# A change to a kernel

A Trainium2 kernel in raw Bass. Each change is traced through the code before it is run; then its result is given, and at the end why.

## The inputs

From the reference program:

~~~python
D_MODEL = 1024
BATCH = 1
SEQ = 256
DEPTH = 2
CHUNK = 64
Q_BLOCK = 128
EPS = 1e-6
SB_HEAD_DIM = 64
SB_WIDTH = D_MODEL // 2
SB_HEADS = SB_WIDTH // SB_HEAD_DIM
CONV_WIDTH = D_MODEL // 2
CONV_KERNEL = 31
EVEN_IN = 3 * SB_WIDTH + 2 * CONV_WIDTH
EVEN_MIX = SB_WIDTH + CONV_WIDTH
DIFF_HEAD_DIM = 64
DIFF_HEADS = D_MODEL // (2 * DIFF_HEAD_DIM)
DIFF_V_DIM = 2 * DIFF_HEAD_DIM
DIFF_QK_WIDTH = DIFF_HEADS * 2 * DIFF_HEAD_DIM
ODD_IN = 2 * DIFF_QK_WIDTH + DIFF_HEADS * DIFF_V_DIM
ODD_MIX = DIFF_HEADS * DIFF_V_DIM
ALIBI_MAX_EXP = 8.0
N_GROUPS = 4
EXPERTS_PER_GROUP = 8
N_EXPERTS = N_GROUPS * EXPERTS_PER_GROUP
TOP_K = 2
D_EXPERT = D_MODEL // 2
MOE_BLOCK = 256
N_EVEN = (DEPTH + 1) // 2
N_ODD = DEPTH // 2
kernel_name = "hybrid_stickbreak_conformer_diffattn_hmoe"
~~~

The reference program's inputs, by name, type and shape:

~~~text
x: float32 [1, 256, 1024]
c: float32 [1, 1024]
w_ada: float32 [2, 1024, 6144]
b_ada: float32 [2, 6144]
mix_norm_g: float32 [2, 1024]
ffn_norm_g: float32 [2, 1024]
even_w_in: float32 [1, 1024, 2560]
conv_b_glu: float32 [1, 1024]
conv_dw: float32 [1, 31, 512]
conv_dw_b: float32 [1, 512]
conv_ln_g: float32 [1, 512]
conv_ln_b: float32 [1, 512]
even_w_out: float32 [1, 1024, 1024]
odd_w_in: float32 [1, 1024, 3072]
qk_norm_q: float32 [1, 64]
qk_norm_k: float32 [1, 64]
lambda_q1: float32 [1, 64]
lambda_k1: float32 [1, 64]
lambda_q2: float32 [1, 64]
lambda_k2: float32 [1, 64]
diff_sub_g: float32 [1, 128]
odd_w_out: float32 [1, 1024, 1024]
moe_w_group: float32 [2, 1024, 4]
moe_b_group: float32 [2, 4]
moe_w_router: float32 [2, 1024, 32]
moe_b_router: float32 [2, 32]
moe_w_gate: float32 [2, 32, 1024, 512]
moe_w_up: float32 [2, 32, 1024, 512]
moe_w_down: float32 [2, 32, 512, 1024]
~~~

## The kernel

This version passes the check below. Parts that the changes do not touch are left out, as marked.

~~~python
import math
from contextlib import ExitStack
import concourse.bass as bass
from concourse import mybir
P = 128
F32 = mybir.dt.float32
BF16 = mybir.dt.bfloat16
I32 = mybir.dt.int32
U32 = mybir.dt.uint32
ALU = mybir.AluOpType
ACT = mybir.ActivationFunctionType
AX = mybir.AxisListType
# ... lines 13 to 16 left out
SIGMOID_FLOOR = -43.0
def build_trunk(nc, x, c, w_ada, b_ada, mix_norm_g, ffn_norm_g, even_w_in, conv_b_glu, conv_dw, conv_dw_b,
# ... lines 19 to 21 left out
    _, S, D = x.shape
    TB = S // P
    KD = D // P
    TAPS, CONV = conv_dw.shape[1:]
    CB = CONV // P
    PAD = TAPS - 1
    HD = 64
    NPAIR = (even_w_in.shape[2] - 2 * CONV) // 3 // P
# ... lines 30 to 43 left out
    HALF = 512
# ... lines 45 to 49 left out
    with ctx:
# ... lines 51 to 56 left out
        HT = sb("h_or_mix_T", [P, KD, S])
        GATE = sb("gate_rows", [P, 2, D])
        PART = sb("ada_partials", [P, 4, 256])
        SHIFT = sb("shift", [P, 4, KD])
        SCALE = sb("scale", [P, 4, KD])
# ... lines 62 to 68 left out
        BEFORE = sb("before", [P, P], BF16)
# ... lines 70 to 75 left out
        CV1 = sb("conv_taps", [P, TAPS * CB])
        CV2 = sb("small_cols", [P, 32])
        EPSC = CV2[:, 31:32]
# ... lines 79 to 116 left out
        CSQ = part_of(3072, CB, S)
        CACC = part_of(4288, CB, S)
        SPe = part_of(5312, 2, 2, 3 * P)
        PRe = part_of(6848, 2, 2, 3 * P)
        RSTD = part_of(8384, S)
# ... lines 122 to 151 left out
        PS = ctx.enter_context(nc.psum_tensor("psum", [P, 8, 512], F32))
# ... lines 153 to 170 left out
        ada_copied = sem("ada_copied")
        ada_joined = sem("ada_joined")
        ada_ready = sem("ada_ready")
# ... lines 174 to 186 left out
        fail_sum_in = sem("fail_sum_in")
        fails_masked = sem("fails_masked")
        logs_ready = sem("logs_ready")
        logs_min = sem("logs_min")
        probs_exp = sem("probs_exp")
        probs_masked = sem("probs_masked")
        pv_done = sem("pv_done")
        heads_out = sem("heads_out")
        conv_done = sem("conv_done")
        conv_mean = sem("conv_mean")
        conv_centred = sem("conv_centred")
        conv_squared = sem("conv_squared")
        conv_var = sem("conv_var")
        conv_rstd = sem("conv_rstd")
        conv_floor = sem("conv_floor")
        conv_exp = sem("conv_exp")
        conv_out = sem("conv_out")
# ... lines 204 to 268 left out
        def copies_by(n):
            return COPIED.index(n) + 1
# ... lines 271 to 283 left out
        SPOT = ([slab[2] for slab in head_slabs] + list(TURNS[0]) * (6 * EP // RING)
                + [slab[2] for slab in mid_slabs] + list(TURNS[1]) * (6 * EP // RING))
# ... lines 286 to 291 left out
        def slab_index(kind, arg):
            for n, s in enumerate(head_slabs):
                if s[:2] == (kind, arg):
                    return n
            for n, s in enumerate(mid_slabs):
                if s[:2] == (kind, arg):
# ... lines 298 to 304 stand in the diff
        out_srcs = {"even_out": even_w_out[0].rearrange("(k p) n -> p k n", p=P),
                    "odd_out": odd_w_out[0].rearrange("(k p) n -> p k n", p=P)}
        gate_src = moe_w_gate.rearrange("l e (p k) f -> l p e (k f)", k=KD)
        up_src = moe_w_up.rearrange("l e (p k) f -> l p e (k f)", k=KD)
        down_src = moe_w_down.rearrange("l e (p k) n -> l p e (k n)", k=KF)
        def wide(n, cols=1024):
            return place(n)[:, 0:KD * cols].rearrange("p (k n) -> p k n", k=KD)
        def pair_slab(n):
            return place(n).rearrange("p (e n) -> p e n", e=2)
        def quarter(n, half):
            return place(n)[:, half * WIDE * QUARTER:(half + 1) * WIDE * QUARTER].rearrange("p (e n) -> p e n", e=WIDE)
# ... lines 316 to 334 left out
        def _(sp):
            def load_fixed(n, kind, arg):
                if kind == "ada":
                    src = ada_src[arg // 6, :, :, (arg % 6) * D:(arg % 6 + 1) * D]
                    dst = wide(n)
                elif kind in ("even_in", "odd_in"):
# ... lines 341 to 343 left out
                    dst = wide(n, cols)
                else:
                    src, dst = out_srcs[kind], wide(n)
# ... lines 347 to 350 left out
            def load_unit(L, k, half, quad):
                n = MOE0[L] + k
                src = (gate_src, up_src, down_src)[k % 6 // 2]
                sp.dma_start(pair_slab(n)[:, half:half + 1, :],
                             src[L, :, bass.ds(quad * WIDE + (k % 2 * 2 + half), 1), :]).then_inc(
                    (slab_in, rest_in)[half][SPOT[n]], 16)
            def load_quarter(L, k, half):
                n = MOE0[L] + k
                at = (2 * (k % 2) + half) * QUARTER
                src, quad = (gate_src, 0) if k < 2 else (down_src, EP - 1)
                sp.dma_start(quarter(n, half), src[L, :, quad * WIDE:(quad + 1) * WIDE, at:at + QUARTER]).then_inc(
                    (slab_in, rest_in)[half][SPOT[n]], 16)
            def load_experts(L):
                for k in range(RING):
# ... lines 365 to 368 left out
                    for half in range(2):
                        if k < 2:
                            load_quarter(L, k, half)
                        else:
                            load_unit(L, k, half, 0)
                for k in range(2):
                    for half in range(2):
                        if k + half < 2:
                            sp.wait_ge(first_quarters, 3 * L + 2 * k + half + 1)
                        else:
                            sp.wait_ge(gate_done, EP * L + 1)
                        load_unit(L, k + RING, half, 0)
# ... lines 381 to 391 left out
                for k in range(LAST - RING, LAST + 2 - RING):
                    sp.wait_ge(*slab_free(k % 6 // 2, EP * (L + 1)))
                    for half in range(2):
                        load_quarter(L, k + RING, half)
# ... lines 396 to 423 left out
            for u in range(4):
                h, t = divmod(u, 2)
                sp.wait_ge(x_added, 2 * ADDS - 4 + u + 1)
                sp.dma_start(out[0, t * P:(t + 1) * P, h * HALF:(h + 1) * HALF],
                             X[:, t, h * HALF:(h + 1) * HALF]).then_inc(out_stored, 16)
            sp.wait_ge(out_stored, 16 * 4)
        @block.gpsimd
        def _(pool):
            g = nc.gpsimd
            steps = [0]
            def link(ins):
                steps[0] += 1
                ins.then_inc(pool_step, 1)
                pool.wait_ge(pool_step, steps[0])
# ... lines 438 to 440 left out
            link(g.memset(EPSC[:, :], EPS))
# ... lines 442 to 460 left out
            g.tensor_copy(WR[:, :, :, 8:NL], WRE[:, :, :, :]).then_inc(router_packed, 1)
            def keep_past(tile, i, ready, done):
                pool.wait_ge(ready, i + 1)
                for h in range(2):
                    for at in (0, 2 * P):
# ... lines 466 to 477 stand in the diff
                    pool.wait_ge(cols_ready, 4)
                if h >= 2:
                    pool.wait_ge(scores_max, h - 1)
                g.tensor_scalar(BIAS[:, h % 2, :], NDIST[:, :], 2.0 ** (-8.0 * (h + 1) / NH), 0.0,
                                ALU.mult, ALU.add).then_inc(head_bias, 1)
        @block.scalar
        def _(act):
            a = nc.scalar
            steps = [0]
            def link(ins):
                steps[0] += 1
                ins.then_inc(act_step, 1)
                act.wait_ge(act_step, steps[0])
# ... lines 491 to 494 left out
            rows = [(CROW[0:TAPS * CB, 0, :], conv_dw[0].rearrange("t (b c) -> (t b) c", c=P)),
# ... lines 496 to 506 left out
            a.activation(CCOL[:, 1, :], CCOL[:, 1, :], ACT.Exp, scale=-1.0).then_inc(cond_exp, 1)
            def norm_statistics(stage, t):
                if stage:
                    act.wait_ge(x_added, ADDS - 1 + t)
                link(a.activation(XN[:, t, :, :].rearrange("p k q -> p (k q)"), X[:, t, :], ACT.Square,
                                  accum_out=STAT[:, t:t + 1]))
                link(a.activation(STAT[:, 2 + t:3 + t], STAT[:, t:t + 1], ACT.Ln, scale=1.0 / D, bias=EPSC[:, 0:1]))
                a.activation(STAT[:, 2 + t:3 + t], STAT[:, 2 + t:3 + t], ACT.Exp, scale=-0.5).then_inc(norm_stat, 1)
            def mixed_statistics(L, t):
                for h in range(2):
                    act.wait_ge(x_mixed, 4 * L + 2 * t + h + 1)
                    link(a.activation(XN[:, t, 4 * h:4 * h + 4, :].rearrange("p k q -> p (k q)"), X[:, t, h * HALF:(h + 1) * HALF],
                                      ACT.Square, scale=D ** -0.5, accum_out=STAT[:, 4 * (1 - h) + t:4 * (1 - h) + t + 1]))
                    if h == 0:
                        link(a.activation(STAT[:, 4 + t:5 + t], STAT[:, 4 + t:5 + t], ACT.Identity, bias=EPSC[:, 0:1]))
                link(a.activation(STAT[:, 2 + t:3 + t], STAT[:, t:t + 1], ACT.Ln, scale=1.0, bias=STAT[:, 4 + t:5 + t]))
                a.activation(STAT[:, 2 + t:3 + t], STAT[:, 2 + t:3 + t], ACT.Exp, scale=-0.5).then_inc(norm_stat, 1)
            def take_turned(stage, t):
                act.wait_ge(xn_turned, 4 * stage + 2 * t + 2)
                bank = turned_banks(stage, t)[1]
                a.copy(HT[:, KD // 2:KD, t * P:(t + 1) * P], PS[:, bank, :].rearrange("p (k q) -> p k q", q=P)).then_inc(h_act, 1)
            def modulate(stage, t):
                act.wait_ge(ada_ready, 3 * stage + 2)
                act.wait_ge(xn_turned, 4 * stage + 2 * t + 2)
                bank = turned_banks(stage, t)[1]
                for k in range(KD // 2, KD):
                    ins = a.activation(HT[:, k, t * P:(t + 1) * P], PS[:, bank, (k % 4) * P:(k % 4 + 1) * P], ACT.Identity,
                                       scale=SCALE[:, stage, k:k + 1], bias=SHIFT[:, stage, k:k + 1])
                ins.then_inc(h_act, 1)
            def copy_partials(n):
                act.wait_ge(ada_summed, sums_by(n))
                a.copy(PART[:, PART_SLOT[n], :], PS[:, ADA_BANK[n], 0:256]).then_inc(ada_copied, 1)
# ... lines 539 to 565 left out
            def sigmoid(t, done):
                link(a.activation(t, t, ACT.Exp, scale=-1.0))
                link(a.activation(t, t, ACT.Ln, bias=1.0))
                a.activation(t, t, ACT.Exp, scale=-1.0).then_inc(done, 1)
            act.wait_ge(glu_out, 8)
            sigmoid(CACC[:, :, :], glu_exp)
            for u in range(8, 18):
                take_projection(u)
            def soft_logs(i):
                act.wait_ge(z_ready, i + 1)
                if i >= 2:
                    act.wait_ge(logs_ready, i - 1)
                b = 2 * (i % 2)
                v = SPe[:, i % 2, :, :]
                link(a.activation(v, PS[:, b:b + 2, 0:3 * P], ACT.Abs))
                link(a.activation(v, v, ACT.Exp, scale=-1.0))
                a.activation(v, v, ACT.Ln, bias=1.0).then_inc(softlog, 1)
# ... lines 583 to 613 stand in the diff
                take_turned(stage, 0)
                mixed_statistics(L, 1)
                take_turned(stage, 1)
                if L == 0:
                    act.dma_start(GATE[:, 0, :], b_ada[1, 2 * D:3 * D].partition_broadcast(P)).then_inc(gate_bias_in, 16)
                act.wait_ge(group_top, L + 1)
                for t in range(TB):
                    a.activation(RT[:, 8 + 2 * t:10 + 2 * t, :].rearrange("p a b -> p (a b)")[:, 0:NG],
                                 GL8[:, t, 0:NG], ACT.Exp, bias=RT[:, 0, t:t + 1],
                                 accum_out=RT[:, 1, t:t + 1]).then_inc(group_exp, 1)
                act.wait_ge(expert_top, L + 1)
                a.activation(RT[:, 5, :], RT[:, 4, :], ACT.Exp).then_inc(expert_exp, 1)
                copy_partials(6 * L + 5)
                def spread(count, buf):
                    act.wait_ge(gathered, count * 2)
                    for k in range(KD // 2, KD):
                        a.activation(XT[:, buf, k, :], PS[:, 2 + k // 4, (k % 4) * P:(k % 4 + 1) * P], ACT.Identity,
                                     scale=SCALE[:, stage, k:k + 1], bias=SHIFT[:, stage, k:k + 1]).then_inc(xt_act, 1)
                spread((EP + 1) * L + 1, 0)
                a.preload_act_table_set("exp_and_others")
                with act.Fori(0, EP // UNROLL) as i:
                    for j in range(UNROLL):
                        n = i * UNROLL + (EP * L + j)
                        act.wait_ge(gate_done, n + 1)
                        a.activation(TH[:, :], PS[:, 0, :], ACT.Tanh, scale=0.5).then_inc(tanh_done, 1)
# ... lines 639 to 646 left out
                with act.If(count > SLOT):
                    with act.Fori(0, EP2 * ROUNDS) as step:
                        act.wait_ge(m["gate"], step + 1)
                        a.activation(TH[:, :], PS[:, 0, :], ACT.Tanh, scale=0.5).then_inc(m["tanh"], 1)
# ... lines 651 to 661 left out
            def exps(h):
                act.wait_ge(scores_max, h + 1)
                for cc in range(2):
                    for t in range(TB):
                        v = SCo[:, h % 2, cc, t * P:(1 + 2 * t) * P]
                        k = 2 * cc + t
                        ins = a.activation(v, v, ACT.Exp, bias=STo[:, h % 2, 4 + k:5 + k], accum_out=STo[:, h % 2, 8 + k:9 + k])
                        ins.then_inc(scores_exp, 1)
            act.wait_ge(lam_sum, 1)
            a.activation(LAM[:, 2:4], LAM[:, 0:2], ACT.Exp).then_inc(lam_exp, 1)
            for u in range(20):
                if u < 18:
                    act.wait_ge(proj_done, 18 + u + 1)
                if u < 16:
                    if u >= 2:
                        act.wait_ge(qk_mean, u - 1)
                    a.activation(SQo[u % 2][:, :], PS[:, u % 4, 0:S], ACT.Square).then_inc(qk_squared, 1)
                if 1 <= u <= 16:
# ... lines 680 to 683 left out
                    link(a.activation(RSo[w % 2][:, :], PS[:, 4 + w % 2, 0:S], ACT.Ln, scale=1.0 / HD, bias=EPSC[:, 0:1]))
                    a.activation(RSo[w % 2][:, :], RSo[w % 2][:, :], ACT.Exp, scale=-0.5).then_inc(qk_rstd, 1)
# ... lines 686 to 688 left out
                if u >= 16:
                    v = u - 16
                    a.copy(Vo[:, v // 2, (v % 2) * HALF:(v % 2 + 1) * HALF], PS[:, 6 + u % 2, :]).then_inc(v_out, 1)
            def out_rstd(h):
# ... lines 693 to 695 left out
                link(a.activation(RSo[0][:, :], PS[:, 7, 0:S], ACT.Ln, scale=1.0 / P, bias=EPSC[:, 0:1]))
                a.activation(RSo[0][:, :], RSo[0][:, :], ACT.Exp, scale=-0.5).then_inc(o_rstd, 1)
            for h in range(NH):
# ... lines 699 to 704 left out
                if h == 0:
                    copy_partials(fills1[h])
                act.wait_ge(o_done, h + 1)
                a.activation(SQo[0][:, :], PS[:, 3, 0:S], ACT.Square).then_inc(o_squared, 1)
# ... lines 709 to 711 left out
        def _(dve):
            v = nc.vector
            steps = [0]
            def link(ins):
                steps[0] += 1
                ins.then_inc(dve_step, 1)
                dve.wait_ge(dve_step, steps[0])
            dve.wait_ge(cond_in, 16)
            v.tensor_scalar(CCOL[:, 1, :], CCOL[:, 0, :], SIGMOID_FLOOR, None, ALU.max).then_inc(cond_negated, 1)
# ... lines 721 to 725 left out
            def take_modulation(n):
                L, j = divmod(n, 6)
                st = 2 * L + j // 3
                if j % 3 < 2:
                    if n in COPIED:
                        dve.wait_ge(ada_copied, copies_by(n))
                        sums, picked = PART[:, PART_SLOT[n], :], PART[:, 0, :].rearrange("p (k q) -> p k q", k=KD)
                    else:
                        dve.wait_ge(ada_summed, sums_by(n))
                        sums, picked = PS[:, ADA_BANK[n], 0:256], PICK
                    link(v.tensor_tensor(picked.rearrange("p k q -> p q k"), sums.rearrange("p (q k) -> p q k", k=KD),
                                         OWN[:, :].unsqueeze(2).broadcast_to([P, 32, KD]), ALU.mult))
                    link(v.tensor_reduce((SHIFT, SCALE)[j % 3][:, st, :], picked, AX.X, ALU.add))
                if j in (0, 3):
                    v.tensor_tensor(SHIFT[:, st, :], SHIFT[:, st, :], BADA[:, n, :], ALU.add).then_inc(ada_ready, 1)
                elif j in (1, 4):
                    link(v.tensor_tensor(SCALE[:, st, :], SCALE[:, st, :], BADA[:, n, :], ALU.add))
                    v.scalar_tensor_tensor(out=SCALE[:, st, :], in0=SCALE[:, st, :], scalar=1.0, in1=GAIN[:, st, :],
                                           op0=ALU.add, op1=ALU.mult).then_inc(ada_ready, 1)
                else:
                    dve.wait_ge(ada_joined, n // 3 + 1)
                    row = GATE[:, j // 3, :]
                    if L == 0:
                        dve.wait_ge(vectors_in, 16 * N_VECTORS)
                    else:
                        dve.wait_ge(gate_bias_in, 32)
                    link(v.tensor_tensor(row[:, 0:HALF], PS[:, 6, :], row[:, 0:HALF], ALU.add))
                    v.tensor_tensor(row[:, HALF:D], PS[:, ADA_BANK[n], :], row[:, HALF:D], ALU.add).then_inc(ada_ready, 1)
# ... lines 754 to 757 left out
            def modulate(stage, t):
                dve.wait_ge(ada_ready, 3 * stage + 2)
                dve.wait_ge(xn_turned, 4 * stage + 2 * t + 1)
                bank = turned_banks(stage, t)[0]
                for k in range(KD // 2):
                    ins = v.tensor_scalar(HT[:, k, t * P:(t + 1) * P], PS[:, bank, k * P:(k + 1) * P], SCALE[:, stage, k:k + 1],
                                          SHIFT[:, stage, k:k + 1], ALU.mult, ALU.add)
                ins.then_inc(h_dve, 1)
            def add_mixed(L, t):
                dve.wait_ge(ada_ready, 9 if L else 3)
# ... lines 768 to 774 stand in the diff
            dve.wait_ge(consts_ready, 1)
            v.tensor_reduce(OWN[:, :], IDENT[:, :].rearrange("p (g q) -> p q g", g=4), AX.X, ALU.add)
            for t in range(TB):
                normalise(0, t)
            dve.wait_ge(norm_in[0], 16 * 3)
            take_modulation(0)
            dve.wait_ge(rows_turned, 2)
            v.tensor_copy(CV1[:, :], PS[:, 6, 0:TAPS * CB]).then_inc(cols_ready, 1)
            v.tensor_copy(CV2[:, 0:23], PS[:, 6, P:P + 23]).then_inc(cols_ready, 1)
            take_modulation(1)
# ... lines 785 to 787 left out
            v.tensor_scalar(CV2[:, 23:24], CV2[:, 20:21], 1.0 - LAM0, None, ALU.mult)
            v.tensor_scalar(CV2[:, 24:25], CV2[:, 21:22], QSCALE, None, ALU.mult).then_inc(cols_ready, 1)
            link(v.memset(CIN[:, :, 0:PAD], 0.0))
            for b in range(CB):
                dve.wait_ge(proj_done, b + 1)
                v.tensor_scalar(CIN[:, b, PAD:PAD + S], PS[:, b % 4, 0:S], CV2[:, b:b + 1], None,
                                ALU.add).then_inc(glu_out, 1)
            for b in range(CB):
                dve.wait_ge(proj_done, CB + b + 1)
                v.tensor_scalar(CACC[:, b, :], PS[:, (CB + b) % 4, 0:S], CV2[:, 4 + b:5 + b], SIGMOID_FLOOR,
                                ALU.add, ALU.max).then_inc(glu_out, 1)
            def glu():
                dve.wait_ge(glu_exp, 1)
                link(v.tensor_tensor(CIN[:, :, PAD:PAD + S], CIN[:, :, PAD:PAD + S], CACC[:, :, :], ALU.mult))
            def conv_taps(lo, hi):
                for j in range(lo, hi):
                    for b in range(CB):
                        src = CIN[:, b, j:j + S]
                        tap = CV1[:, j * CB + b:j * CB + b + 1]
                        if j == 0:
                            ins = v.tensor_scalar(CACC[:, b, :], src, tap, CV2[:, 8 + b:9 + b], ALU.mult, ALU.add)
                        else:
                            dve.wait_ge(conv_done, CB * (j - 1) + b + 1)
                            ins = v.scalar_tensor_tensor(out=CACC[:, b, :], in0=src, scalar=tap, in1=CACC[:, b, :],
                                                         op0=ALU.mult, op1=ALU.add)
                        ins.then_inc(conv_done, 1)
            def soft_plus(i):
                dve.wait_ge(softlog, i + 1)
                b = 2 * (i % 2)
# ... lines 817 to 864 stand in the diff
            link(v.memset(NDIST[0:HD, HD:P], NEG))
            v.memset(NDIST[0:HD, P + 3 * HD:3 * P], NEG).then_inc(cols_ready, 1)
            dve.wait_ge(vectors_in, 16 * N_VECTORS)
            for n in range(2):
                link(v.tensor_tensor(LAMV[:, 2 * n, :], LAMV[:, 2 * n, :], LAMV[:, 2 * n + 1, :], ALU.mult))
# ... lines 870 to 882 left out
            def moe(L):
                stage = 2 * L + 1
                for t in range(TB):
                    add_mixed(L, t)
                    if t == 0:
                        dve.wait_ge(router_packed, 2)
                        dve.wait_ge(ada_ready, 3 * stage + 2)
# ... lines 890 to 892 left out
                    v.tensor_copy(HT[:, 0:KD // 2, t * P:(t + 1) * P],
# ... lines 894 to 976 left out
                dve.wait_ge(ada_ready, 6 * (L + 1))
# ... lines 978 to 981 left out
                with dve.Fori(0, EP // UNROLL) as i:
                    for j in range(UNROLL):
# ... lines 984 to 1008 left out
                        for h in range(2):
                            dve.wait_ge(down_done, n * 2 + (h + 1))
                            v.tensor_tensor(YS[:, h * HALF:(h + 1) * HALF], PS[:, 6 + h, :],
                                            GATE[:, 1, h * HALF:(h + 1) * HALF], ALU.mult).then_inc(y_ready, 1)
# ... lines 1013 to 1016 left out
                with dve.If(count > SLOT):
                    v.tensor_scalar(RANK[:, :, :], RANK[:, :, :], float(SLOT2 - SLOT), None, ALU.add).then_inc(m["dve"], 1)
                    with dve.Fori(0, ROUNDS) as r:
# ... lines 1020 to 1027 left out
                        with dve.Fori(0, EP2) as q:
# ... lines 1029 to 1060 left out
                            for h in range(2):
                                v.tensor_tensor(YS[:, h * HALF:(h + 1) * HALF], PS[:, 6 + h, :],
                                                GATE[:, 1, h * HALF:(h + 1) * HALF], ALU.mult).then_inc(m["dve"], 1)
# ... lines 1064 to 1102 left out
            for h in range(NH):
# ... lines 1104 to 1117 left out
                if h - 1 in fills1:
                    take_modulation(fills1[h - 1])
# ... lines 1120 to 1126 left out
        def _(pe):
            def mm(out_, lhsT, rhs, first, last, **kw):
                return pe.matmul(out_, lhsT, rhs, start=first, stop=last, **kw)
# ... lines 1130 to 1133 left out
            def modulation_sums(n, lo=0, hi=KD):
                s = slab_index("ada", n)
                if lo == 0:
                    slab_ready(s)
                    if n in (0, 8):
                        pe.wait_ge(cond_in_place, 1 + n // 8)
                    if n in (3, 5):
                        pe.wait_ge(ada_copied, copies_by({3: 6, 5: 7}[n]))
                    elif n > 1:
                        pe.wait_ge(ada_ready, {2: 1, 6: 2, 7: 3, 4: 4, 8: 8, 9: 8, 10: 9, 11: 10}[n])
                cond = CREP if n in ADA_HEAD else CREP1
                for k in range(lo, hi):
                    if k == ADA_FIRST:
                        rest_ready(s)
                    for g in range(4):
                        ins = mm(PS[32 * g:32 * g + 32, ADA_BANK[n], 0:256], cond[:, k, :], wide(s)[:, k, 256 * g:256 * g + 256],
                                 k == 0, k == KD - 1, skip_group_check=True)
                if hi == KD:
                    ins.then_inc(ada_summed, 1)
            def gate_join(n):
                pe.wait_ge(ada_copied, copies_by(n))
                if n == 2:
                    pe.wait_ge(cols_ready, 2)
                for g in range(4):
                    bank, at = (6, ADA_BANK[n])[g // 2], 256 * (g % 2)
                    ins = mm(PS[:, bank, at:at + 256], IDENT[:, 32 * g:32 * g + 1].broadcast_to([P, P]), PART[:, PART_SLOT[n], :],
                             True, True, skip_group_check=True)
                ins.then_inc(ada_joined, 1)
            def small_columns():
                pe.wait_ge(rows_in, 16 * N_ROWS)
                pe.transpose(PS[:, 6, 0:TAPS * CB], CROW[0:TAPS * CB, 0, :], IDENT[0:TAPS * CB, 0:TAPS * CB]).then_inc(rows_turned, 1)
# ... lines 1165 to 1179 left out
            def project_T(bank, w, cols, first_of=None, tiles=range(KD)):
                for k in tiles:
                    if first_of is not None and k == KD // 2:
                        rest_ready(first_of)
                    ins = mm(PS[:, bank, 0:S], w[:, k, cols:cols + P], HT[:, k, :], k == 0, k == KD - 1,
                             skip_group_check=True)
                return ins
            def project(bank, w, cols, t, first_of=None):
                for k in range(KD):
                    if first_of is not None and k == KD // 2:
                        rest_ready(first_of)
                    ins = mm(PS[:, bank, :], HT[:, k, t * P:(t + 1) * P], w[:, k, cols:cols + HALF], k == 0, k == KD - 1)
                return ins
            mixed = {}
            def mix_out(L, u, blocks):
                t, h = divmod(u, 2)
                slab = slab_index(("even_out", "odd_out")[L], 0)
# ... lines 1197 to 1206 stand in the diff
                    ins.then_inc(wout_done, 1)
            pe.wait_ge(consts_ready, 1)
            for t in range(TB):
                turn_xn(0, t)
            modulation_sums(0)
            small_columns()
            modulation_sums(1)
            s = slab_index("even_in", 1)
            slab_ready(s)
            for half in range(2):
                if half == 1:
                    rest_ready(s)
                for u in range(CB):
                    for tokens in (slice(0, P), slice(P, S)) if u == 0 and half == 0 else (slice(0, S),):
                        if half == 0:
                            h_in_place(0, tokens.stop // P)
                        for k in range(half * KD // 2, (half + 1) * KD // 2):
                            ins = mm(PS[:, u, tokens], wide(s)[:, k, HALF + u * P:HALF + (u + 1) * P], HT[:, k, tokens],
                                     k == 0 and tokens.start == 0, k == KD - 1, skip_group_check=True)
                    if half == 1:
                        ins.then_inc(proj_done, 1)
            for u in range(CB, 18):
# ... lines 1229 to 1237 left out
                if u < 8:
                    ins = project_T(u % 4, wide(s, CONV), (u - 4) * P, first_of)
                elif u < 10:
                    ins = project(u % 4, wide(s), 0, u - 8)
                else:
                    ins = project_T(u % 4, wide(s), (u - 10) * P, first_of)
                ins.then_inc(proj_done, 1)
            def logits(i):
                if i == 0:
                    pe.wait_ge(qkv_out, 10)
                if i >= 2:
                    pe.wait_ge(logs_min, i - 1)
                for h in range(2):
                    r = slice(h * HD, (h + 1) * HD)
                    b = 2 * (i % 2) + h
                    mm(PS[:, b, 0:S], KTe[r, i, 0:P], QTe[r, i, :], True, True)
                    ins = mm(PS[:, b, S:S + P], KTe[r, i, P:S], QTe[r, i, P:S], False, True, skip_group_check=True)
                ins.then_inc(z_ready, 1)
            def tails(i):
                pe.wait_ge(fails_masked, 4 * (i + 1))
                for h in range(2):
                    b = 2 * (i % 2) + h
                    s = SPe[:, i % 2, h, :]
                    mm(PS[:, b, 0:3 * P], NEGTRI[:, :], s, False, True, skip_group_check=True)
                    ins = mm(PS[:, b, P:S], NEGONE[:, :], s[:, S:S + P], False, True, skip_group_check=True)
                ins.then_inc(logs_ready, 1)
            def values(i):
                pe.wait_ge(probs_masked, 4 * (i + 1))
                if i:
                    pe.wait_ge(heads_out, i)
                for h in range(2):
                    cols = slice(i * P + h * HD, i * P + (h + 1) * HD)
                    pr = PRe[:, i % 2, h, :]
                    o = PS[h * HD:(h + 1) * HD, 7, :]
                    mm(o[:, 0:S], Ve[:, 0, cols], pr[:, 0:S], True, True, skip_group_check=True)
                    ins = mm(o[:, P:S], Ve[:, 1, cols], pr[:, S:S + P], False, True, skip_group_check=True)
                ins.then_inc(pv_done, 1)
            logits(0)
            logits(1)
            modulation_sums(2)
            modulation_sums(6)
            def channel_sum(tile, at):
# ... lines 1280 to 1329 stand in the diff
                        pe.wait_ge(router_packed, 2)
                        for k in range(KD):
                            ins = mm(PS[:, 6, 0:NL], SHIFT[:, stage, k:k + 1].broadcast_to([P, P]), WR[:, L, k, :],
                                     k == 0, k == KD - 1, skip_group_check=True)
                        ins.then_inc(shift_in, 1)
                        modulation_sums(6 * L + 5, 0, KD // 2)
                        turn_xn(stage, t)
                    h_in_place(stage, t + 1)
                    for k in range(KD):
                        for e in range(2):
                            at = t * P + e * HD
                            ins = mm(PS[e * HD:(e + 1) * HD, 7, t * NL:(t + 1) * NL], HT[:, k, at:at + HD],
                                     WRS[:, k, :], k == 0, k == KD - 1, skip_group_check=True)
                ins.then_inc(logits_done, 1)
                modulation_sums(6 * L + 5, KD // 2, KD)
                pe.wait_ge(onehot_ready, L + 1)
                mm(PS[:, 7, P:P + NE], BEFORE[:, :], CHOSEN[:, 0, :], True, True, skip_group_check=True)
                mm(PS[:, 7, P + NE:P + 2 * NE], BEFORE[:, :], CHOSEN[:, 1, :], True, False, skip_group_check=True)
                mm(PS[:, 7, P + NE:P + 2 * NE], ALL[:, :], CHOSEN[:, 0, :], False, True,
                   skip_group_check=True).then_inc(rank_done, 1)
                mm(PS[:, 0, 0:NE], ALL[:, :], CHOSEN[:, 0, :], True, False, skip_group_check=True)
                mm(PS[:, 0, 0:NE], ALL[:, :], CHOSEN[:, 1, :], False, True,
                   skip_group_check=True).then_inc(counted, 1)
                def gather(buf, done):
                    for k in range(KD):
                        for t in range(TB):
                            ins = mm(PS[:, 2 + k // 4, (k % 4) * P:(k % 4 + 1) * P], XN[:, t, k, :], SG[:, buf, t, :],
# ... lines 1357 to 1365 left out
                def widen(matrix, slabs, xt, done):
                    w = all_in(slabs)
                    for k in range(KD):
                        for e in range(WIDE):
                            ins = mm(PS[e * SLOT:(e + 1) * SLOT, matrix, :], xt[:, k, e * SLOT:(e + 1) * SLOT],
                                     w[e][:, k * F:(k + 1) * F], k == 0, k == KD - 1, skip_group_check=True)
                    ins.then_inc(done, 1)
                def narrow(slabs):
                    w = all_in(slabs)
                    for h in range(2):
                        for k in range(KF):
                            for e in range(WIDE):
                                ins = mm(PS[e * SLOT:(e + 1) * SLOT, 6 + h, :], HIDT[:, k, e * SLOT:(e + 1) * SLOT],
                                         w[e][:, k * D + h * HALF:k * D + (h + 1) * HALF], k == 0, k == KF - 1,
                                         skip_group_check=True)
                        ins.then_inc(down_done, 1)
                def quarters(slabs):
                    return [((slab_in, rest_in)[half][SPOT[n]], land, quarter(n, half)) for n, land in slabs for half in range(2)]
                def widen_first(slabs, xt, taken):
                    for part, (arrived, land, w) in enumerate(quarters(slabs)):
                        pe.wait_ge((xt_dve, xt_act)[part // 2], taken + 2 * (part % 2 + 1))
                        pe.wait_ge(arrived, land)
                        for k in (2 * part, 2 * part + 1):
                            for e in range(WIDE):
                                ins = mm(PS[e * SLOT:(e + 1) * SLOT, 0, :], xt[:, k, e * SLOT:(e + 1) * SLOT],
                                         w[:, e, k % 2 * F:(k % 2 + 1) * F], k == 0, k == KD - 1, skip_group_check=True)
                        ins.then_inc(first_quarters if part < 3 else gate_done, 1)
                def narrow_last(slabs):
                    for k, (arrived, land, w) in enumerate(quarters(slabs)):
                        pe.wait_ge(arrived, land)
                        for h in range(2):
                            for e in range(WIDE):
                                ins = mm(PS[e * SLOT:(e + 1) * SLOT, 6 + h, :], HIDT[:, k, e * SLOT:(e + 1) * SLOT],
                                         w[:, e, h * HALF:(h + 1) * HALF], k == 0, k == KF - 1, skip_group_check=True)
# ... lines 1400 to 1403 left out
                def widen_pair(bank, w, xt, done):
                    for k in range(KD):
                        for e in range(2):
                            ins = mm(PS[e * SLOT2:(e + 1) * SLOT2, bank, :], xt[:, k, e * SLOT2:(e + 1) * SLOT2],
# ... lines 1408 to 1424 left out
                def combine(buf, done, y):
                    for u in range(4):
# ... lines 1427 to 1431 left out
                        mm(PS[:, 4 + t, :], SWT[:, buf, t, :], YS[:, h * HALF:(h + 1) * HALF], True, True).then_inc(combined, 1)
# ... lines 1433 to 1436 left out
                def quad(i, j, first=False, last=False):
# ... lines 1438 to 1451 left out
                    pe.wait_ge(ada_ready, 6 * (L + 1))
# ... lines 1453 to 1509 left out
            def head_sums(u):
# ... lines 1511 to 1513 left out
                mm(PS[:, 4 + u % 2, 0:S], HEADSUM[:, :], SQo[u % 2][:, :], True, True).then_inc(qk_mean, 1)
# ... lines 1515 to 1549 left out
            def head_mean(h):
                pe.wait_ge(o_squared, h + 1)
                mm(PS[:, 7, 0:S], ONES[:, :], SQo[0][:, :], True, True, skip_group_check=True).then_inc(o_mean, 1)
# ... lines 1553 to 1609 left out
~~~

## The check

Each version is built for the chip and then run in the instruction-level simulator with its race detector on. The run must end, and the outputs must be finite and agree with the reference within bounds. A version can fail by a data race, a semaphore race, a deadlock, NaN or inf, wrong values, a read of memory that it has not written, or a refusal by the build. The simulator fills memory that was never written with NaN and refuses most reads of bytes that still belong to an earlier tile. The race detector takes semaphore waits and drains, with what follows from them, as order. Queue order serves between TensorE's matmuls and transposes, except in the row-tile case below; on another engine it does not order a compute instruction's write after an earlier compute instruction's read, whatever the distance. It also counts as data races, when nothing orders them, two engines on one PSUM bank and 32-partition quadrant, reads included; two matmuls from different row tiles of one tiling mode into one bank and quadrant; and two Pool instructions in which different Q7 cores both read or both write the same 16 partitions, the cores being counted from each operand's start partition. A wait on an engine's compute instruction covers its earlier compute instructions. Most reads of SBUF or PSUM bytes last written under another tensor's name are refused, padding included.

## Change 1, to the kernel above

~~~diff
--- before.py
+++ after.py
@@ -298,7 +298,7 @@
                     return MID0 + n
         def turned_banks(stage, t):
             return (0, 1) if (t == 0) == (stage == 0) else (2, 3)
-        mixed_banks = ((6, 5, 0, 1), (4, 5, 0, 1))
+        mixed_banks = (4, 5, 0, 1)
         ada_src = w_ada.rearrange("l (p k) n -> l p k n", k=KD)
         even_in_src = even_w_in[0].rearrange("(p k) n -> p k n", k=KD)
         odd_in_src = odd_w_in[0].rearrange("(p k) n -> p k n", k=KD)
@@ -466,12 +466,11 @@
                         v = tile[:, i % 2, h, at:at + P]
                         g.affine_select(out=v, in_=v, compare_op=ALU.is_gt, fill=0.0, base=0,
                                         pattern=[[1, P]], channel_multiplier=-1).then_inc(done, 1)
-            for i in range(2):
-                keep_past(SPe, i, fail_sum_in, fails_masked)
-            for i in range(NPAIR):
-                if 1 <= i < NPAIR - 1:
-                    keep_past(SPe, i + 1, fail_sum_in, fails_masked)
-                keep_past(PRe, i, probs_exp, probs_masked)
+            for half in ((0, 1), (2, 3)):
+                for i in half:
+                    keep_past(SPe, i, fail_sum_in, fails_masked)
+                for i in half:
+                    keep_past(PRe, i, probs_exp, probs_masked)
             for h in range(NH):
                 if h == 0:
                     pool.wait_ge(qk_out, 16)
@@ -583,31 +582,32 @@
             def take_heads(i):
                 act.wait_ge(pv_done, i + 1)
                 a.copy(HT[:, i, :], PS[:, 7, 0:S]).then_inc(heads_out, 1)
+            def probabilities(i):
+                act.wait_ge(logs_min, i + 1)
+                v = PRe[:, i % 2, :, :]
+                a.activation(v, v, ACT.Exp).then_inc(probs_exp, 1)
             soft_logs(0)
             soft_logs(1)
             copy_partials(2)
             copy_partials(6)
-            for i in range(NPAIR):
-                act.wait_ge(logs_min, i + 1)
-                v = PRe[:, i % 2, :, :]
-                a.activation(v, v, ACT.Exp).then_inc(probs_exp, 1)
-                if i == 1:
-                    copy_partials(7)
-                if i:
-                    take_heads(i - 1)
-                if i == 1:
-                    act.wait_ge(conv_centred, 1)
-                    a.activation(CSQ[:, :, :], CACC[:, :, :], ACT.Square).then_inc(conv_squared, 1)
-                if i == 1:
-                    act.wait_ge(conv_var, 1)
-                    link(a.activation(RSTD[:, :], PS[:, 6, S:2 * S], ACT.Ln, scale=1.0 / CONV, bias=EPSC[:, 0:1]))
-                    a.activation(RSTD[:, :], RSTD[:, :], ACT.Exp, scale=-0.5).then_inc(conv_rstd, 1)
-                if i + 2 < NPAIR:
-                    soft_logs(i + 2)
-                if i == 2:
-                    act.wait_ge(conv_floor, 1)
-                    sigmoid(CSQ[:, :, :], conv_exp)
-            take_heads(NPAIR - 1)
+            probabilities(0)
+            probabilities(1)
+            take_heads(0)
+            soft_logs(2)
+            take_heads(1)
+            soft_logs(3)
+            copy_partials(7)
+            probabilities(2)
+            probabilities(3)
+            take_heads(2)
+            act.wait_ge(conv_centred, 1)
+            a.activation(CSQ[:, :, :], CACC[:, :, :], ACT.Square).then_inc(conv_squared, 1)
+            take_heads(3)
+            act.wait_ge(conv_var, 1)
+            link(a.activation(RSTD[:, :], PS[:, 6, S:2 * S], ACT.Ln, scale=1.0 / CONV, bias=EPSC[:, 0:1]))
+            a.activation(RSTD[:, :], RSTD[:, :], ACT.Exp, scale=-0.5).then_inc(conv_rstd, 1)
+            act.wait_ge(conv_floor, 1)
+            sigmoid(CSQ[:, :, :], conv_exp)
             def moe(L):
                 stage = 2 * L + 1
                 mixed_statistics(L, 0)
@@ -768,7 +768,7 @@
                 for h in range(2):
                     u = 2 * t + h
                     dve.wait_ge(wout_done, 4 * L + u + 1)
-                    y = PS[:, mixed_banks[L][u], :]
+                    y = PS[:, mixed_banks[u], :]
                     link(v.tensor_tensor(y, y, GATE[:, 0, h * HALF:(h + 1) * HALF], ALU.mult))
                     xs = X[:, t, h * HALF:(h + 1) * HALF]
                     v.tensor_tensor(xs, y, xs, ALU.add).then_inc(x_mixed, 1)
@@ -817,48 +817,51 @@
                 s = SPe[:, i % 2, :, :]
                 v.scalar_tensor_tensor(out=s, in0=PS[:, b:b + 2, 0:3 * P], scalar=0.0, in1=s,
                                        op0=ALU.max, op1=ALU.add).then_inc(fail_sum_in, 1)
-            glu()
-            late_taps = TAPS - 6
-            conv_taps(0, late_taps)
-            soft_plus(0)
-            soft_plus(1)
-            for i in range(NPAIR):
+            def floor_logs(i):
                 dve.wait_ge(logs_ready, i + 1)
                 if i >= 2:
                     dve.wait_ge(pv_done, i - 1)
                 b = 2 * (i % 2)
                 v.tensor_scalar(PRe[:, i % 2, :, :], PS[:, b:b + 2, 0:3 * P], 0.0, None, ALU.min).then_inc(logs_min, 1)
-                if i == 0:
-                    take_modulation(2)
-                    conv_taps(late_taps, TAPS)
-                if i == 1:
-                    dve.wait_ge(conv_mean, 1)
-                    for b in range(CB):
-                        ins = v.scalar_tensor_tensor(out=CACC[:, b, :], in0=PS[:, 6, 0:S], scalar=-1.0 / CONV,
-                                                     in1=CACC[:, b, :], op0=ALU.mult, op1=ALU.add)
-                    ins.then_inc(conv_centred, 1)
-                if i == 2:
-                    take_modulation(4)
-                    dve.wait_ge(conv_rstd, 1)
-                    for b in range(CB):
-                        ins = v.scalar_tensor_tensor(out=CACC[:, b, :], in0=CACC[:, b, :], scalar=CV2[:, 12 + b:13 + b],
-                                                     in1=RSTD[:, :], op0=ALU.mult, op1=ALU.mult)
-                    link(ins)
-                    for b in range(CB):
-                        ins = v.tensor_scalar(CSQ[:, b, :], CACC[:, b, :], CV2[:, 16 + b:17 + b], SIGMOID_FLOOR,
-                                              ALU.add, ALU.max)
-                    ins.then_inc(conv_floor, 1)
-                if i == 3:
-                    dve.wait_ge(conv_exp, 1)
-                    for b in range(CB):
-                        ins = v.scalar_tensor_tensor(out=HT[:, NPAIR + b, :], in0=CACC[:, b, :],
-                                                     scalar=CV2[:, 16 + b:17 + b], in1=CSQ[:, b, :],
-                                                     op0=ALU.add, op1=ALU.mult)
-                    ins.then_inc(conv_out, 1)
-                if i + 2 < NPAIR:
-                    soft_plus(i + 2)
-                if i == 0:
-                    take_modulation(3)
+            glu()
+            EARLY = 25
+            conv_taps(0, EARLY)
+            soft_plus(0)
+            conv_taps(EARLY, EARLY + 1)
+            soft_plus(1)
+            conv_taps(EARLY + 1, EARLY + 2)
+            floor_logs(0)
+            conv_taps(EARLY + 2, EARLY + 3)
+            floor_logs(1)
+            take_modulation(2)
+            conv_taps(EARLY + 3, TAPS - 1)
+            soft_plus(2)
+            conv_taps(TAPS - 1, TAPS)
+            soft_plus(3)
+            take_modulation(3)
+            floor_logs(2)
+            floor_logs(3)
+            take_modulation(4)
+            dve.wait_ge(conv_mean, 1)
+            for b in range(CB):
+                ins = v.scalar_tensor_tensor(out=CACC[:, b, :], in0=PS[:, 6, 0:S], scalar=-1.0 / CONV,
+                                             in1=CACC[:, b, :], op0=ALU.mult, op1=ALU.add)
+            ins.then_inc(conv_centred, 1)
+            dve.wait_ge(conv_rstd, 1)
+            for b in range(CB):
+                ins = v.scalar_tensor_tensor(out=CACC[:, b, :], in0=CACC[:, b, :], scalar=CV2[:, 12 + b:13 + b],
+                                             in1=RSTD[:, :], op0=ALU.mult, op1=ALU.mult)
+            link(ins)
+            for b in range(CB):
+                ins = v.tensor_scalar(CSQ[:, b, :], CACC[:, b, :], CV2[:, 16 + b:17 + b], SIGMOID_FLOOR,
+                                      ALU.add, ALU.max)
+            ins.then_inc(conv_floor, 1)
+            dve.wait_ge(conv_exp, 1)
+            for b in range(CB):
+                ins = v.scalar_tensor_tensor(out=HT[:, NPAIR + b, :], in0=CACC[:, b, :],
+                                             scalar=CV2[:, 16 + b:17 + b], in1=CSQ[:, b, :],
+                                             op0=ALU.add, op1=ALU.mult)
+            ins.then_inc(conv_out, 1)
             dve.wait_ge(consts_ready, 1)
             link(v.scalar_tensor_tensor(out=NDIST[:, :], in0=NDIST[:, :], scalar=-1.0, in1=NDIST[:, :],
                                         op0=ALU.mult, op1=ALU.min))
@@ -1197,10 +1200,10 @@
                 if (L, 0) not in mixed:
                     slab_ready(slab)
                     rest_ready(slab)
-                    pe.wait_ge(ada_ready, 6 * L + 5)
+                    pe.wait_ge(ada_ready, (3, 11)[L])
                 done = mixed.setdefault((L, u), set())
                 for k in blocks:
-                    ins = mm(PS[:, mixed_banks[L][u], :], HT[:, k, t * P:(t + 1) * P], wide(slab)[:, k, h * HALF:(h + 1) * HALF],
+                    ins = mm(PS[:, mixed_banks[u], :], HT[:, k, t * P:(t + 1) * P], wide(slab)[:, k, h * HALF:(h + 1) * HALF],
                              not done, len(done) == KD - 1, skip_group_check=True)
                     done.add(k)
                 if len(done) == KD:
@@ -1280,50 +1283,48 @@
                 for b in range(CB):
                     ins = mm(PS[:, 6, at:at + S], ONES[:, :], tile[:, b, :], b == 0, b == CB - 1, skip_group_check=True)
                 return ins
-            for i in range(NPAIR):
-                tails(i)
-                if i == 0:
-                    gate_join(2)
-                    modulation_sums(3)
-                    logits(2)
-                if i == 1:
-                    modulation_sums(7)
-                    pe.wait_ge(conv_done, TAPS * CB)
-                    pe.wait_ge(ada_ready, 4)
-                    channel_sum(CACC, 0).then_inc(conv_mean, 1)
-                    values(0)
-                    modulation_sums(4)
-                    pe.wait_ge(conv_squared, 1)
-                    channel_sum(CSQ, S).then_inc(conv_var, 1)
-                    logits(3)
-                if i == 2:
-                    values(1)
-                    pe.wait_ge(conv_rstd, 1)
-                    pe.wait_ge(heads_out, 1)
-                    for u in range(2):
-                        mix_out(0, u, (0,))
-                if i == 3:
-                    values(2)
-                    pe.wait_ge(heads_out, 2)
-                    for u in range(2):
-                        mix_out(0, u, (1,))
-            values(NPAIR - 1)
-            pe.wait_ge(heads_out, NPAIR - 1)
+            tails(0)
+            gate_join(2)
+            tails(1)
+            modulation_sums(3)
+            values(0)
+            logits(2)
+            modulation_sums(7)
+            values(1)
+            logits(3)
+            modulation_sums(4)
+            tails(2)
+            pe.wait_ge(ada_copied, copies_by(7))
+            pe.wait_ge(heads_out, 2)
+            mix_out(0, 0, (0, 1))
+            tails(3)
+            values(2)
+            pe.wait_ge(conv_done, TAPS * CB)
+            channel_sum(CACC, 0).then_inc(conv_mean, 1)
+            values(3)
+            pe.wait_ge(ada_ready, 5)
+            mix_out(0, 1, (0, 1))
+            for u in (2, 3):
+                mix_out(0, u, (0, 1))
+            pe.wait_ge(conv_squared, 1)
+            channel_sum(CSQ, S).then_inc(conv_var, 1)
+            pe.wait_ge(heads_out, 3)
+            for u in range(4):
+                mix_out(0, u, (2,))
+            pe.wait_ge(heads_out, NPAIR)
+            for u in range(4):
+                mix_out(0, u, (3,))
+            pe.wait_ge(conv_out, 1)
             for u in range(2):
-                mix_out(0, u, (2,))
-            mix_out(0, 2, (0, 1, 2))
-            pe.wait_ge(conv_out, 1)
-            mix_out(0, 2, (4, 5, 6, 7))
-            pe.wait_ge(heads_out, NPAIR)
-            for u in range(2):
-                mix_out(0, u, (4, 5, 6, 7, 3))
+                mix_out(0, u, (4, 5, 6, 7))
             def moe(L):
                 stage = 2 * L + 1
                 mix_out(L, 2, [k for k in range(KD) if k not in mixed[L, 2]])
-                before = (4, 1)[L]
-                mix_out(L, 3, range(before))
+                left = [k for k in range(KD) if k not in mixed.get((L, 3), ())]
+                before = (2, 1)[L]
+                mix_out(L, 3, left[:before])
                 turn_xn(stage, 0)
-                mix_out(L, 3, range(before, KD))
+                mix_out(L, 3, left[before:])
                 pe.wait_ge(router_ready, 2 * L + 1)
                 for t in range(TB):
                     if t:
~~~

### Trace

1. Hunks in order.
 - `mixed_banks` becomes one tuple (4, 5, 0, 1). For L=0, u=0 moves from PSUM bank 6 to bank 4.
 - Pool: `keep_past` order becomes SPe 0,1, PRe 0,1, SPe 2,3, PRe 2,3 (`fail_sum_in`, `fails_masked`, `probs_exp`, `probs_masked`).
 - ACT: the pair loop is unrolled, with new places for `take_heads`, `soft_logs`, `copy_partials(7)` and the convolution activations.
 - DVE `add_mixed`: indexing follows the new tuple.
 - DVE: `floor_logs` is split out; taps are interleaved; `take_modulation` and the conv norm move.
 - PE `mix_out`: the entry wait becomes `(3, 11)[L]`.
 - PE: unrolled order, four partial mixes; `moe` uses `left` and `before`.

2. Counts. Each `keep_past` gives 4 increments (2 heads × 2 offsets), so after SPe 0..3 `fails_masked` is 4, 8, 12, 16, as `tails(i)` expects, and `probs_masked` likewise. Taps: 0–24, 25, 26, 27, `conv_taps(28, 30)`, then 30. With TAPS = 31 and CB = 4, `conv_done` reaches 124, in rising j, so the inner wait `CB * (j - 1) + b + 1` is always on an earlier tap. `ada_ready` still rises in order 0,1,2,3,4, giving 1..5.

3. Does the first half deadlock? PE `tails(0)` needs `fails_masked` 4, from `soft_plus(0)`, from ACT `soft_logs(0)`. `gate_join(2)` needs ACT `copy_partials(2)`, which stands after `soft_logs(1)` and needs only the sums issued before. `tails(1)` needs `soft_plus(1)`, which does not wait on PE beyond `logits(1)`. `modulation_sums(3)` needs the copy of 6. `values(0)` needs PRe 0 masked: DVE `floor_logs(0)` (`logs_ready` 1), ACT `probabilities(0)`, Pool after SPe 1. `logits(2)` needs `logs_min` 1. `modulation_sums(7)` needs `ada_ready` 3; `take_modulation(2)` follows `floor_logs(1)`, whose `logs_ready` 2 came from `tails(1)`. `values(1)` needs `heads_out` 1, from `take_heads(0)` after `probabilities(1)`. No cycle so far.

4. The middle. `logits(3)` needs `logs_min` 2. `modulation_sums(4)` needs `ada_ready` 4, so DVE must pass `soft_plus(2)` and `soft_plus(3)`. The latter needs ACT `soft_logs(3)`: `take_heads(1)` needs `pv_done` 2, and `z_ready` 4 is from `logits(3)`; both are ahead of `modulation_sums(4)` on PE. `take_modulation(3)` needs the sums of 3, also ahead. `tails(2)` needs Pool SPe 2, queued after PRe 1, which is already satisfiable. The wait on `copies_by(7)` is met by `copy_partials(7)` right after `soft_logs(3)`. This closes.

5. The last trips. `tails(3)`: `fails_masked` 16 from `soft_plus(3)`. `values(2)` needs `floor_logs(2)`, `probabilities(2)` and Pool PRe 2, with `heads_out` 2. `values(3)` needs `heads_out` 3; ACT `take_heads(2)` follows `probabilities(3)`, whose `logs_min` 4 comes from `tails(3)`. `ada_ready` 5 comes from `take_modulation(4)`, after `floor_logs(3)`. Then conv_mean → centred → squared → var → rstd → floor → exp → conv_out runs: ACT `take_heads(3)` stands between the square and the `conv_var` wait and needs `pv_done` 4, issued on PE before its `conv_squared` wait. No deadlock.

6. Rings. Can `soft_logs(2)` overwrite SPe slot 0 early? It waits `logs_ready` ≥ 1, which follows `tails(0)`, the last reader. `floor_logs(2)` overwrites PRe slot 0 after `pv_done` ≥ 1; `floor_logs(3)` slot 1 after 2. `logits(2)` overwrites banks 0,1 after `logs_min` 1, which orders both the ACT Abs read and the DVE reads. Closed.

7. Bank 6. `gate_join(2)` fills it, and `take_modulation(2)` reads it before `ada_ready` 3. The removed `pe.wait_ge(ada_ready, 4)` before `channel_sum(CACC, 0)` is replaced by the same wait inside `modulation_sums(4)`, earlier on PE. `channel_sum(CSQ, S)` has a starting flag that clears the bank's bits, but the Trainium skill's PSUM page says data stays, and the mean group is finished. The DVE read of the mean ends before `conv_centred`, hence before `conv_squared`. The variance read by Ln ends before `conv_rstd`, hence before `conv_out`, which PE awaits ahead of the MoE's bank 6 use.

8. Banks 4 and 5. `ADA_BANK` is left out. The waits show reuse chains: 2 awaits the take of 0, 7 the take of 2, 5 the copy of 7; 6 awaits the take of 1, 3 the copy of 6, 4 the take of 3. That suggests two banks, {0,2,7,5} and {1,6,3,4}. The new waits fit bank 4 for the first and 5 for the second: `copies_by(7)` precedes `mix_out(0, 0, (0, 1))`, and `ada_ready` 5 precedes `mix_out(0, 1, ...)`. Were the two swapped, bank 4 could meet `take_modulation(4)`; the values are unseen, so this rests on the fit.

9. Can `modulation_sums(5, 0, KD // 2)` in `moe`, which only waits for the copy of 7, overwrite u=0's sum in bank 4? It comes after `turn_xn(stage, 0)` on PE. X tile 0 is complete at `x_mixed` 1 and 2, each incremented by the add that reads `y`. `turn_xn`'s own wait is left out, but at this stage it turns X tile 0 after these adds, so the bank is drained first.

10. Banks 0 and 1 for u=2,3. The last earlier readers are `floor_logs(2)` and the preceding ACT/DVE reads; PE `values(2)` awaited `probs_masked` 12, downstream of `logs_min` 3. The first block starts with `not done` true. In `moe(0)`, `mixed[0, 2]` holds 0–3 and `left` for u=3 is [4,5,6,7], split 2 and 2, so `done` reaches 8 for each u. For L=1, `mixed.get((1, 3), ())` is empty and the split is 1 and 7, as before. `turned_banks(1, 0)` is (2, 3), clear of the open groups; tile 1's (0, 1) needs x after `wout_done` 3 and 4.

11. HT. `heads_out` 2 precedes blocks 0,1, 3 precedes block 2, NPAIR precedes block 3, and `conv_out` precedes 4–7. Before `moe`, only other HT blocks are written while mixes read. Bank 7 is guarded by `heads_out` in `values`.

12. DVE same-engine hazards. `take_modulation` links its product and reduction, so PICK is safe to reuse. The centring write of CACC waits `conv_mean`, which covers all taps; the scaling write waits `conv_rstd`, after the square and both sums. The CSQ write for the floor follows PE's read through `conv_var` and `conv_rstd`. EPSC and constants are unchanged.

13. Weighing: no certain fault. The riskiest new access is the first mix in bank 4, closed by `pe.wait_ge(ada_copied, copies_by(7))` under the inferred bank map. Slab order for 2, 6, 3, 7, 4, even_out is unchanged, so loads meet the same sequence. A pass is forecast, with the residual risk in `ADA_BANK` and the unseen SP waits.

Verdict before the run: it passes the check (chance of passing: 84 in 100).

### Result

The version passed the check.

## Why change 1 passed

A near version deadlocked:

~~~text
DeadlockException: Deadlock detected!
simulate(): machine quiescent with 54 timeline(s) still parked — deadlock:
  core 0 I-1714: parked on SemWait { wait: SyncWait { sync_type: semaphore, id: 140, ant_name: Some("softlog"), wait_mode: sem_ge_imm, wait_value: Some(4), wait_reg: None }, receive_overhead_ns: 7 }
  core 0 I-3245: parked on SemWait { wait: SyncWait { sync_type: semaphore, id: 127, ant_name: Some("ada_ready"), wait_mode: sem_ge_imm, wait_value: Some(3), wait_reg: None }, receive_overhead_ns: 29 }
[cut]
~~~

From that version to this one:

~~~diff
--- before.py
+++ after.py
@@ -834,9 +834,9 @@
             conv_taps(EARLY + 2, EARLY + 3)
             floor_logs(1)
+            take_modulation(2)
             conv_taps(EARLY + 3, TAPS - 1)
             soft_plus(2)
             conv_taps(TAPS - 1, TAPS)
             soft_plus(3)
-            take_modulation(2)
             take_modulation(3)
             floor_logs(2)
~~~

The change could most easily have broken on the place of `take_modulation(2)` in the VectorE program. TensorE runs `modulation_sums(7)` before `values(1)` and `logits(3)`, and its map `7: 3` makes it wait for `ada_ready` 3, the increment that `take_modulation(2)` gives. In the passing version that call stands right after `floor_logs(1)`. It needs `ada_joined` 1 from `gate_join(2)`, and TensorE issues that earlier, so the wait is met.

The near version had the call after `soft_plus(3)`. `soft_plus(3)` waits for `softlog` 4 from `soft_logs(3)`. That needs `z_ready` 4 from `logits(3)`, which stands behind the parked `modulation_sums(7)`. `take_heads(1)`, ahead of `soft_logs(3)` on ScalarE, also needs `values(1)`, which is equally behind it.

The message shows both ends: `softlog` with `wait_value: Some(4)` is likely VectorE in `soft_plus(3)`, and `ada_ready` with `wait_value: Some(3)` is likely TensorE in `modulation_sums(7)`; it names no engine. The rule comes from the code: each engine passes its own waits in program order, so an increment must not stand behind a wait that depends on it.

On a chip. No chip run of this version is shown, and a pass in the simulator leaves that open.

The trace in hindsight. Step 3 decided it: it tied `modulation_sums(7)` to `ada_ready` 3 and found `take_modulation(2)` after `floor_logs(1)`; it did not say that this is ahead of `soft_plus(3)`, which the diff shows. Step 4 then followed `soft_logs(3)` back to `logits(3)`. 

Step 8 rested on a guess, since `ADA_BANK` is left out, and step 9 on the unprinted wait of `turn_xn`. The pass settles both doubts for the simulator: no bank conflict or wrong value turned up. The unseen load waits named in step 13 also caused no deadlock. The pass does not prove the bank map itself.

To carry over. When per-engine programs are reordered, take each wait that now stands ahead of other work on one engine and check that the increment it needs does not stand, on its own engine, behind a wait which that work must satisfy.
